# A change to a kernel

A Trainium2 kernel in raw Bass. Each change is traced through the code before it is run; then its result is given, and at the end why.

## The inputs

From the reference program:

~~~python
D_MODEL = 1024
BATCH = 1
SEQ = 512
DEPTH = 1
CHUNK = 64
BAND_CHUNKS = 9
ATTN_HEADS = 8
HEAD_DIM = 64
ATTN_WIDTH = ATTN_HEADS * HEAD_DIM
POOL_WINDOWS = (2, 4, 8, 16)
POOL_GROUPS = len(POOL_WINDOWS)
POOL_WIDTH = D_MODEL // 2
POOL_GROUP_DIM = POOL_WIDTH // POOL_GROUPS
MAX_REL_DIST = 256
N_REL = 2 * MAX_REL_DIST + 1
D_FF = 2816
CONV_WIDTH = 3
N_BRANCH = 2
IN_WIDTH = 3 * ATTN_WIDTH + POOL_WIDTH + N_BRANCH * D_MODEL
EPS = 1e-6
D_MIX = D_MODEL
D_PLE = 256
DA = D_MIX // 2
HA = 4
DA_V = DA // HA
DA_QK = DA_V // 2
DB = D_MIX - DA
HB = 16
DB_H = DB // HB
D_IN = 3 * DA + 3 * DB
GRID_W = 64
WIN_R = 8
WIN_C = 16
Q_COLS = 16
K_COLS = 32
ROPE_THETA = 10000.0
Q_BLOCK = 128
NEG = -1e30
N_GROUPS = 4
EXPERTS_PER_GROUP = 8
N_EXPERTS = N_GROUPS * EXPERTS_PER_GROUP
TOP_K = 2
D_EXPERT = 512
MOE_BLOCK = 128
_drawn_inputs = setup_inputs
def setup_inputs(seed=0):
    out = dict(first_inputs(seed))
    for name, value in second_inputs(seed + 1).items():
        if name != "x":
            out[name + "_2"] = value
    return out
def setup_inputs(seed=0):
    import zlib
    import numpy as np
    out = dict(_drawn_inputs(seed))
    spreads = {}
    factors = {'b_gate': 7.363,
     'rel_bias': 3.162,
     'conv_b': 3.314,
     'g_mix_2': 3.873,
     'g_qa_2': 4.955,
     'g_ka_2': 4.646,
     'lam_q1_2': 3.019,
     'g_sub_2': 5.012,
     'g_qb_2': 8.0,
     'g_kb_2': 8.0,
     'rpb_2': 5.716,
     'g_ffn_2': 3.219,
     'g_plg_2': 32.985,
     'g_ple_2': 35.725}
    for name, (base, spread) in spreads.items():
        noise = np.random.default_rng([zlib.crc32(name.encode()), seed]).standard_normal(out[name].shape)
        drawn = base * np.exp(spread * noise) if base else spread * noise
        out[name] = __import__('jax').numpy.asarray(drawn.astype(out[name].dtype))
    for name, factor in factors.items():
        out[name] = (out[name] * factor).astype(out[name].dtype)
    return out
~~~

## The kernel

This version passes the check below. Parts that the changes do not touch are left out, as marked.

~~~python
from collections import deque
from contextlib import ExitStack
import numpy as np
import concourse.bass as bass
from concourse import mybir
F32 = mybir.dt.float32
F32R = mybir.dt.float32r
I32 = mybir.dt.int32
ACT = mybir.ActivationFunctionType
ALU = mybir.AluOpType
AX = mybir.AxisListType.X
NTOK, D = 512, 1024
TT, KD = 4, 8
# ... lines 14 to 20 stand in the diff
A0 = 14336
NATILE = 6
NS_MOE = 7
NS_ONCE = 5
NE = 32
NPAIR = NE // 2
C = 64
EPS = 1e-6
# ... lines 29 to 44 left out
BIG = {"mix_post": 0, "ffn_post": 1024, "ple": 2048}
for _i, _n in enumerate(("mix_pre", "ffn_pre", "mix2", "ffn2", "plg")):
    BIG[_n] = 3072 + NROWS + 1024 * _i
# ... lines 48 to 61 left out
def unit_order():
    keys = [("in", i) for i in range(8)]
    for i in range(4):
        keys += [("ap", i), ("ga", i), ("gb", i)] if i else [("ga", 0), ("ap", 0), ("gb", 0)]
    keys += [("wo", i) for i in range(4)]
    for us, ds in ffn_order():
        for u in us:
            keys += [("uv", u), ("ug", u)]
        keys += [("dn", d) for d in ds]
# ... lines 71 to 81 stand in the diff
    return keys, ndense
def stagger(count, steps, gap=3):
# ... lines 84 to 89 left out
        self.filled, self.emptied, self.at, self.turn = [0] * 8, [0] * 8, {}, 0
    def put(self, key, banks=range(8), counted=True):
        b = banks[self.turn % len(banks)]
        self.turn += 1
        self.at[key] = (b, self.filled[b], self.emptied[b])
        self.filled[b] += counted
        self.emptied[b] += 1
class Steps:
    def __init__(self, sem):
        self.sem, self.n = sem, 0
    def mark(self, ins):
        ins.then_inc(self.sem, 1)
        self.n += 1
def build(nc, x_d, wd, w1_d, w3_d, w2_d, cols_d, rows_d, cst_d, wr_d, wpg_d, pT_d, tb_d, nb_d, out_d):
    with ExitStack() as ctx:
        def sb(name, shape, dt=F32):
            return ctx.enter_context(nc.sbuf_tensor(name, shape, dt))
        def sem(name):
            return ctx.enter_context(nc.semaphore(name))
# ... lines 109 to 111 left out
        rowb = sb("rowb", [128, D])
# ... lines 113 to 117 left out
        with ExitStack() as s:
            junk = s.enter_context(nc.sbuf_tensor("junk", [128, 2, D], mybir.dt.bfloat16))
        spare = sb("spare", [128, D + 16])
        def overlay(name, o, *shape, dt=F32R):
            with ExitStack() as s:
                if o:
                    s.enter_context(nc.sbuf_tensor(name + "_before", [128, o], F32))
                return s.enter_context(nc.sbuf_tensor(name, [128, *shape], dt))
# ... lines 126 to 132 left out
        S = overlay("S", A0 + 8192, TT, 4 * C)
# ... lines 134 to 141 left out
        M = sb("M", [128, M_SZ])
# ... lines 143 to 154 left out
        def mem(o, *shape):
            n = int(np.prod(shape))
            assert o + n <= M_SZ, (o, shape)
            v = M[:, o:o + n]
            if len(shape) == 2:
                v = v.rearrange("p (a b) -> p a b", a=shape[0])
            if len(shape) == 3:
                v = v.rearrange("p (a b c) -> p a b c", a=shape[0], b=shape[1])
            return v
        def region(o, *shape):
            return mem(R0 + o, *shape)
        def area(o, *shape):
            return mem(A0 + o, *shape)
        o_st = [0]
        def stat(n=1):
            a = st[:, o_st[0]:o_st[0] + n]
            o_st[0] += n
            assert o_st[0] <= 1760
            return a
# ... lines 174 to 178 left out
        d_ident, d_cst, d_cols, d_wpg, d_rows, d_rowb, d_wr, d_pT = (
            sem(n) for n in ("d_ident", "d_cst", "d_cols", "d_wpg", "d_rows", "d_rowb", "d_wr", "d_pT"))
# ... lines 181 to 183 left out
        act_own, dve_own, pool_own = (Steps(sem(n)) for n in ("act_own", "dve_own", "pool_own"))
# ... lines 185 to 196 left out
            sem(n) for n in ("q_spread", "n_neg", "n_exp", "n_norm", "n_pv", "no_hi"))
        o_sq, o_ms, o_sqrt, o_norm, o_hi = (sem(n) for n in ("o_sq", "o_ms", "o_sqrt", "o_norm", "o_hi"))
# ... lines 199 to 205 stand in the diff
        for t in range(TT):
            if t == 2:
# ... lines 208 to 218 left out
        for hp, at in ((1, (4, 5, 6, 7)), (2, (8, 9, 10, 12)), (3, (16, 17, 18, 19))):
            weave_in(("q", hp), *at[:2])
            weave_in(("k", hp), *at[2:])
        for g, at in enumerate(((13, 14), (20, 21), (22, 23), (24, 25))):
# ... lines 223 to 269 left out
        for what in ("h0", "h1", "t0", "hv", "t1"):
# ... lines 271 to 326 left out
        for t in range(TT):
            for h in range(2):
                ps.put(("o2", t, h))
        for t in range(TT):
            for h in range(2):
# ... lines 332 to 345 stand in the diff
                return [("gx", g, kp) for kp in kps if g < NPAIR // 2]
# ... lines 347 to 353 stand in the diff
            MOE += steps_of(p, 0) + gather(0) + scatter(i - 2, 5) + steps_of(p, 1) + scatter(i - 2, 6, 7)
# ... lines 355 to 377 stand in the diff
        for n in range(4):
            for t in range(TT):
                ps.put(("pg", n, t))
        def claim(e, key):
            b, _, emptied = ps.at[key]
            if emptied:
                e.wait_ge(out_of[b], emptied)
            return bank[b], full[b]
        def filled(e, key):
            b, n, _ = ps.at[key]
            e.wait_ge(full[b], n + 1)
            return bank[b], out_of[b]
        def held(key):
            b = ps.at[key][0]
            return bank[b], out_of[b]
        def fills_of(key):
            return full[ps.at[key][0]]
        def taken(e, key):
            b, _, n = ps.at[key]
            e.wait_ge(out_of[b], n + 1)
        keys, NDENSE = unit_order()
        unit = {key: n for n, key in enumerate(keys)}
# ... lines 400 to 433 left out
        for what, *at in MOE:
# ... lines 435 to 441 stand in the diff
        for hp, i in enumerate((0, 3, 5, 6)):
# ... lines 443 to 453 left out
        for g, (_, u) in enumerate(QK):
# ... lines 455 to 459 left out
        for key in [("wo", 0), ("in2", 0), ("in2", 2), ("in2", 4)]:
# ... lines 461 to 477 left out
        def unit_ready(e, n):
            e.wait_ge(w_ready[slot_of[n]], 16 * (slot_round[n] + 1))
# ... lines 480 to 487 left out
        def split_act(e, n):
            hi, _ = split_bufs(n)
            unit_ready(e, n)
            e.activation(hi[:, :], slots[slot_of[n]], ACT.Copy).then_inc(split_hi_done, 1)
        def split_dve(e, n):
            hi, lo = split_bufs(n)
            e.wait_ge(split_hi_done, split_index(n) + 1)
            e.tensor_tensor(lo[:, :], slots[slot_of[n]], hi[:, :], ALU.subtract).then_inc(split_lo_done, 1)
# ... lines 496 to 500 left out
        def split_ready(e, key):
            e.wait_ge(split_lo_done, split_index(unit[key]) + 1)
# ... lines 503 to 513 left out
        NORM_ST = [[[stat(), stat(), stat()] for _ in range(TT)] for _ in range(5)]
        eps = con("eps")
# ... lines 516 to 519 left out
        def load_gain(e, R):
            o = BIG[GAIN_OF[R]]
            e.dma_start(GAIN[R][:, :], rows_d[:, o:o + D].to_broadcast([128, D])).then_inc(d_gain, 16)
        def norm_act(e, R, t, s):
            ss, sq, r = NORM_ST[R][t]
            if s == 0:
                if R == 0:
                    e.wait_ge(d_x[t], 16)
                    e.wait_ge(d_ident, 16)
                if R in (1, 2):
                    e.wait_ge(xadd, 4 * (R - 1) + t + 1)
                if R == 3:
                    taken(e, ("o2", t, 0))
                    taken(e, ("o2", t, 1))
                act_own.mark(e.activation(junk[:, 0, :], X[:, t, :], ACT.Square, accum_out=ss))
                e.wait_ge(act_own.sem, act_own.n)
                e.activation(sq, ss, ACT.Sqrt, scale=1.0 / D, bias=eps).then_inc(n_sqrt, 1)
            if s == 3 and R != 3:
                for h in range(2):
                    b, _ = filled(e, ("n", R, t, h))
                    e.activation(HTH[ht_place(t, h)], b[:, :].rearrange("p (k n) -> p k n", k=4), ACT.Copy).then_inc(n_hi, 1)
            if s == 3 and R == 3:
                b, empties = filled(e, ("n", 3, t, 0))
                e.activation(XNT[ht_place(t, 0)], b[:, :].rearrange("p (k n) -> p k n", k=4), ACT.Copy).then_inc(empties, 1)
        def norm_dve(e, R, t, s):
            ss, sq, r = NORM_ST[R][t]
# ... lines 546 to 556 left out
            if s == 4 and R != 3:
                for h in range(2):
                    b, empties = held(("n", R, t, h))
                    e.wait_ge(n_hi, 2 * (NORM_N[R] + t) + h + 1)
                    e.tensor_tensor(HTL[ht_place(t, h)], b[:, :].rearrange("p (k n) -> p k n", k=4), HTH[ht_place(t, h)],
                                    ALU.subtract).then_inc(empties, 1)
            if s == 3 and R == 3:
                b, empties = filled(e, ("n", 3, t, 1))
# ... lines 565 to 574 stand in the diff
            for h in range(2):
                b, fills = claim(e, ("n", R, t, h))
# ... lines 577 to 583 left out
        RES_ST = [[[stat(2), stat(), stat(), stat()] for _ in range(TT)] for _ in range(2)]
# ... lines 585 to 587 left out
        def res_act(e, Q, t, s):
            ss2, m1, sq, r = RES_ST[Q][t]
            if s == 0 and Q == 0:
                for h in range(2):
                    b, _ = filled(e, ("wo", t, h))
                    e.activation(junk[:, 1, h * 512:(h + 1) * 512], b[:, :], ACT.Square, accum_out=ss2[:, h:h + 1]).then_inc(r_sq, 1)
                e.wait_ge(r_sq, 2 * t + 2)
                act_own.mark(e.activation(m1, ss2[:, 1:2], ACT.Identity, scale=1.0 / D, bias=eps))
                e.wait_ge(act_own.sem, act_own.n)
                e.activation(sq, ss2[:, 0:1], ACT.Sqrt, scale=1.0 / D, bias=m1).then_inc(r_sqrt, 1)
            if s == 0 and Q == 1:
# ... lines 599 to 601 left out
                e.wait_ge(act_own.sem, act_own.n)
                e.activation(sq, ss2[:, 0:1], ACT.Sqrt, scale=1.0 / D, bias=eps).then_inc(r_sqrt, 1)
        def res_dve(e, Q, t, s):
            ss2, m1, sq, r = RES_ST[Q][t]
            tmp = res_tmp(Q, t)
            if s == 0 and Q == 0:
                e.wait_ge(d_rowb, 16)
# ... lines 609 to 613 left out
            if s == 0 and Q == 1:
                for h in range(2):
# ... lines 616 to 618 left out
                    e.tensor_tensor(FACC[:, t, at], b[:, :], FACC[:, t, at], ALU.add).then_inc(empties, 1)
                e.wait_ge(d_rowb, 32)
# ... lines 621 to 624 left out
                e.tensor_tensor(tmp, FACC[:, t, :], rowb[:, :], ALU.mult).then_inc(r_y, 1)
            if s == 1:
# ... lines 627 to 634 left out
                e.scalar_tensor_tensor(out=X[:, t, :], in0=tmp, scalar=r, in1=X[:, t, :], op0=ALU.mult,
                                       op1=ALU.add).then_inc(xadd, 1)
        def gemm3_T(e, key, n0, out, fills, hi, lo, k0=0):
# ... lines 638 to 680 left out
        def evac_act(e, dst, key, scale=None):
            b, empties = filled(e, key)
            e.activation(dst, b[:, :], ACT.Copy, **({} if scale is None else {"scale": scale})).then_inc(empties, 1)
        def evac_dve(e, dst, key, scale=None):
# ... lines 685 to 708 left out
        def load_row(e, name):
            o = BIG[name]
            e.dma_start(rowb[:, :], rows_d[:, o:o + D].to_broadcast([128, D])).then_inc(d_rowb, 16)
# ... lines 712 to 805 left out
        SUMS, pl = [spare[:, 0:528], rowb[:, 0:528]], spare[:, 528:1040]
# ... lines 807 to 848 left out
        def att_act(e):
            e.wait_ge(split_lo_done, NS)
            for i in range(len(ATT) + 3):
                if i < len(ATT):
# ... lines 853 to 857 left out
                    e.activation(P_BUF[i % 3][:, 0:nk], SC[i % 2][:, 0:nk], ACT.Exp, bias=nm,
                                 accum_out=rs).then_inc(a_exp, 1)
# ... lines 860 to 964 left out
        def gate_act(e):
# ... lines 966 to 970 left out
            for i in range(4):
                if i:
                    next_split_act(e, ("ap", i))
                for q, name in enumerate(("ga", "gb")):
                    for j in range(2):
# ... lines 976 to 979 left out
                        e.activation(gate_buf(i, q, j), b[:, :], ACT.Sigmoid,
                                     bias=col("b_gate", 8 * q + 2 * i + j)).then_inc(empties, 1)
# ... lines 982 to 1232 left out
        QK_ST = [[stat(8) for _ in range(3)] for x in range(8)]
        QB_ST = [[stat(64) for _ in range(3)] for G in (2, 3)]
# ... lines 1235 to 1276 left out
        def qk_act(e):
            for G in (0, 1, None):
                u = 4 if G is None else 2 * G
                next_split_act(e, ("in2", u))
                for n in range(TT + 1):
# ... lines 1282 to 1289 left out
                    if n and G is not None:
                        x = 4 * G + n - 1
                        ss, sq, r = QK_ST[x]
# ... lines 1293 to 1297 left out
        def qk_turn_act(e, x):
# ... lines 1299 to 1303 left out
            scale = (0.125, 1.0, gq, col("g_kb"))[G]
            e.activation(dst[:, :, t * 128:(t + 1) * 128], b[:, :].rearrange("p (k n) -> p k n", k=4), ACT.Copy,
                         scale=scale).then_inc(empties, 1)
# ... lines 1307 to 1339 left out
        def qk_scale_dve(e, x):
            G, t = x // 4, x % 4
            ss, sq, r = QK_ST[x]
# ... lines 1343 to 1413 left out
        def woven_dve(e, key):
# ... lines 1415 to 1417 left out
            ss = QB_ST[G - 2][0]
            e.tensor_reduce(ss[:, 16 * t:16 * t + 16], SQ[0].rearrange("p (h d) -> p h d", h=16), AX, ALU.add).then_inc(h_ms, 1)
        def qb_root_act(e, G):
            ss, sq, r = QB_ST[G - 2]
            e.wait_ge(h_ms, 4 * G + 4)
            e.activation(sq, ss, ACT.Sqrt, scale=1.0 / 32, bias=eps).then_inc(h_sqrt, 1)
        def qb_scale_dve(e, G):
            ss, sq, r = QB_ST[G - 2]
# ... lines 1426 to 1441 left out
        OA_ST = [stat(16) for _ in range(3)]
# ... lines 1443 to 1509 left out
        def oa_root_act(e, hs):
            ss, sd, r = OA_ST
# ... lines 1512 to 1514 left out
        def oa_scale_dve(e, n, hs):
            ss, sd, r = OA_ST
# ... lines 1517 to 1710 left out
        def nbr_exp_act(e, i):
# ... lines 1712 to 1715 left out
            for g in range(4):
                e.activation(N_P[i % 3][:, g, :], N_SC[i % 2][:, g, :], ACT.Exp, bias=nm[:, g:g + 1],
                             accum_out=rs[:, g:g + 1]).then_inc(n_exp, 1)
        def nbr_act(e):
            taken(e, ("do", 3))
            for i in range(len(NBR) + 3):
# ... lines 1722 to 1736 left out
                if i >= 3 and NBR[i - 3][1] == 3:
                    hg = NBR[i - 3][0]
                    e.wait_ge(n_pv, i - 2)
                    for jj in range(4):
                        b, _ = held(("no", hg))
                        e.activation(catR[0][:, 4 + hg, :, 16 * jj:16 * jj + 16],
                                     b[:, jj * 128:(jj + 1) * 128].rearrange("p (r c) -> p r c", c=16),
                                     ACT.Copy).then_inc(no_hi, 1)
                if 2 <= i <= len(NBR) + 1:
# ... lines 1746 to 1748 left out
                    for half in range(2):
                        b, empties = filled(e, ("nt", j, half))
                        e.activation(N_PT[j % 2][:, 4 * half:4 * half + 4, :], b[:, :].rearrange("p (g q) -> p g q", g=4),
                                     ACT.Copy).then_inc(empties, 1)
# ... lines 1753 to 1768 left out
        def nbr_dve(e):
            for i in range(len(NBR) + 3):
                if i < len(NBR):
                    nbr_score_dve(e, i)
                if 1 <= i <= len(NBR):
# ... lines 1774 to 1778 left out
                    e.tensor_tensor(P, P, rr.unsqueeze(2).to_broadcast([128, 4, 256]), ALU.mult).then_inc(n_norm, 1)
# ... lines 1780 to 1797 left out
        def out2_pe(e):
# ... lines 1799 to 1810 left out
                route_logits_pe(e, t)
# ... lines 1812 to 1823 stand in the diff
            e.tensor_tensor(dst, b[:, :], dst, ALU.add).then_inc(empties, 1)
        def out2_dve(e):
# ... lines 1826 to 1832 stand in the diff
                norm_dve(e, 3, t, s)
        def out2_pool(e):
# ... lines 1835 to 1846 stand in the diff
                if before == "nbr":
# ... lines 1848 to 1850 left out
                elif before == "out2":
                    filled(e, ("o2", 3, 1))
                elif before < NDENSE:
                    e.wait_ge(split_lo_done, before + 1)
# ... lines 1855 to 1860 stand in the diff
            a = rt_at[0][:, rt_at[1]:rt_at[1] + n]
# ... lines 1862 to 1867 left out
        GL = L[:, :, 0:4]
        gm, gt, gn, goh = rt4(4), rt4(4, 4), rt4(4), rt4(4, 4)
        prod, el, el2, s8, PRE = rt4(4, 32), rt4(4, 8), rt4(4, 8), rt4(4, 8), rt4(4, 32)
        m1, t1, n1, oh1 = rt4(4), rt4(4, 8), rt4(4), rt4(4, 8)
        m2, t2, n2, oh2 = rt4(4), rt4(4, 8), rt4(4), rt4(4, 8)
        mc, cm, nx = rt4(1), rt4(7), rt4(1)
        ge_, gs, gg = rt4(4, 4), rt4(4), rt4(4)
        df, e2_, wa, wb = rt4(4), rt4(4), rt4(4), rt4(4)
# ... lines 1876 to 1878 left out
        def per_token(a, n):
# ... lines 1880 to 1885 stand in the diff
            b, fills = claim(e, ("rl", t))
# ... lines 1887 to 1891 left out
        def route_pe(e):
            b, fills = claim(e, "rlt")
            for t in range(TT):
# ... lines 1895 to 1910 stand in the diff
            dve_own.mark(e.tensor_tensor(t, src, per_token(mx, n), ALU.is_equal))
            e.wait_ge(dve_own.sem, dve_own.n)
            dve_own.mark(e.scalar_tensor_tensor(out=t, in0=t, scalar=-100.0, in1=iota[:, 0:n].unsqueeze(1).to_broadcast([128, 4, n]),
                                                op0=ALU.mult, op1=ALU.add))
# ... lines 1915 to 1919 left out
        def route_dve(e):
# ... lines 1921 to 1945 left out
            for t in range(1, TT):
                e.wait_ge(dve_own.sem, dve_own.n)
                c = e.tensor_tensor(PRE[:, t, :], PRE[:, t - 1, :], SEL[:, t, :], ALU.add)
# ... lines 1949 to 1954 stand in the diff
            e.tensor_reduce(mc, b[:, 128:160], AX, ALU.max).then_inc(empties, 1)
# ... lines 1956 to 1961 stand in the diff
            e.wait_ge(dve_own.sem, dve_own.n)
            e.tensor_copy(nex_i[:, :], nx[0:1, :])
        def weights_act(e):
            e.wait_ge(rt_wexp_in, 1)
            e.activation(ge_, ge_, ACT.Exp).then_inc(rt_wexp, 1)
# ... lines 1967 to 1974 stand in the diff
            dve_own.mark(e.reciprocal(gg, gs))
            e.wait_ge(rt_wexp, 2)
            dve_own.mark(e.tensor_scalar(wa, e2_, 1.0, None, ALU.add))
            e.wait_ge(dve_own.sem, dve_own.n)
            dve_own.mark(e.reciprocal(wa, wa))
# ... lines 1980 to 1989 left out
            for t in range(TT):
                c = e.tensor_tensor(by_group(W32, t), w8[:, t, :].unsqueeze(1).to_broadcast([128, 4, 8]),
                                    goh[:, t, :].unsqueeze(2).to_broadcast([128, 4, 8]), ALU.mult)
            c.then_inc(rt_w32, 1)
        XET = [area(22528 + 2048 * i, 8, 256) for i in range(2)]
        Sw = area(9216, 4, 4 * C)
        SG = [area(19456 + 512 * i, 512) for i in range(2)]
# ... lines 1997 to 2005 stand in the diff
            return slots[slot_of[unit[key]]].rearrange("p (k n) -> p k n", k=k)
        def sc_done(e, p):
            filled(e, ("sc", scat_of[p], 3, 1))
        def moe_pe(e):
            for what, *at in MOE:
                if what == "gx":
                    gather_pe(e, *at)
                if what == "gs":
                    p, = at
                    b, fills = claim(e, ("gs", p))
                    e.wait_ge(m_sw, p // 2 + 1)
# ... lines 2017 to 2021 left out
                if what == "tu":
                    p, = at
                    b, fills = claim(e, ("tu", p))
                    taken(e, ("h3", p))
# ... lines 2026 to 2028 left out
                if what == "down":
# ... lines 2030 to 2037 stand in the diff
                e.wait_ge(n_keep_lo, 4)
            b, fills = claim(e, ("gx", g, kp))
            e.wait_ge(m_s, g + 1)
            for kk in range(2):
                k = 2 * kp + kk
# ... lines 2043 to 2082 left out
        def scatter_pe(e, i, t, h):
# ... lines 2084 to 2088 left out
            b, fills = claim(e, ("sc", i, t, h))
            for p in SCAT[i]:
                for q, Y in enumerate((YH, YL)):
# ... lines 2092 to 2110 stand in the diff
                    b, empties = filled(e, ("gx", g, kp))
                    if g >= 2:
                        filled(e, ("h3", 2 * g - 3))
                    e.activation(XET[g % 2][:, 2 * kp:2 * kp + 2, :].rearrange("p k n -> p (k n)"), b[:, :],
                                 ACT.Copy).then_inc(empties, 1)
# ... lines 2116 to 2121 left out
                if what == "down" and at[1] == 1:
                    p = at[0]
                    taken(e, ("gs", p))
                    if p >= 3:
                        sc_done(e, p - 3)
# ... lines 2127 to 2150 stand in the diff
                    e.tensor_scalar(ST[p % 6][:, :], b[:, :], 0.0, None, ALU.is_gt).then_inc(empties, 1)
                if what == "up" and at[0] == 3 and at[2] == 1:
# ... lines 2153 to 2164 left out
                if what == "down" and at[1] == 1:
                    p = at[0]
                    for h in range(2):
# ... lines 2168 to 2170 left out
                        e.scalar_tensor_tensor(out=YL[p % 3][cut], in0=b[:, :], scalar=WC[p], in1=YH[p % 3][cut], op0=ALU.mult,
                                               op1=ALU.subtract).then_inc(empties, 1)
                if what == "sc":
                    i, t, h = at
                    dst = X[:, t, h * 512:(h + 1) * 512]
# ... lines 2176 to 2186 stand in the diff
            else:
                filled(e, ("gx", g - 1, 3))
                e.wait_ge(m_sw, g)
            for t in range(TT):
# ... lines 2191 to 2210 stand in the diff
                    e.wait_ge(m_s, g + 1)
                    if g == 0:
                        e.wait_ge(rt_w32, 1)
                    else:
                        filled(e, ("gs", 2 * g - 1))
                    for t in range(TT):
# ... lines 2217 to 2230 stand in the diff
                first_loads_sp(e)
                for n in range(2, NDENSE - 2):
                    load_dense(e, n)
# ... lines 2234 to 2239 stand in the diff
                proj_pool(e)
                att_pool(e)
                gate_pool(e)
                wo_pool(e)
                ffn_pool(e)
                ffn_end_pool(e)
                qk_pool(e)
                dif_pool(e)
                nbr_pool(e)
                out2_pool(e)
                moe_pool(e)
            @block.scalar
            def _(e):
                pre_act(e)
                proj_act(e)
                att_act(e)
                gate_act(e)
                wo_act(e)
                ffn_act(e)
                ffn_end_act(e)
                qk_act(e)
                dif_act(e)
                nbr_act(e)
                out2_act(e)
                route_act(e)
                moe_act(e)
            @block.vector
            def _(e):
                pre_dve(e)
                proj_dve(e)
                att_dve(e)
                gate_dve(e)
                wo_dve(e)
                ffn_dve(e)
                ffn_end_dve(e)
                qk_dve(e)
                dif_dve(e)
                nbr_dve(e)
                out2_dve(e)
                route_dve(e)
                moe_dve(e)
            @block.tensor
            def _(e):
                pre_pe(e)
                proj_pe(e)
                att_pe(e)
                gate_pe(e)
                wo_pe(e)
                ffn_pe(e)
                qk_pe(e)
                dif_pe(e)
                nbr_pe(e)
                out2_pe(e)
                route_pe(e)
                moe_pe(e)
        overflow(nc, sem, nex_i, (w1_d, w3_d, w2_d), area, X, (XSH, XSL), OS, RK, W32, iota, col, bank, ident)
# ... lines 2296 to 2312 left out
        def end_act(e):
            for t, s in stagger(TT, 5, 2):
                if t == 3 and s == 0:
# ... lines 2316 to 2321 stand in the diff
                    split_act(e, unit["plg", n + 2])
                b, empties = filled(e, ("pg", n, t))
# ... lines 2324 to 2326 left out
        def end_dve(e):
            for t, s in stagger(TT, 5, 2):
                if t == 3 and s == 1:
# ... lines 2330 to 2335 stand in the diff
                cs, tmp = slice(n * 256, (n + 1) * 256), TMP[i % 3]
                taken(e, ("pg", n, t))
                dve_own.mark(e.tensor_tensor(tmp[:, 0:256], tmp[:, 0:256], PN[:, t, cs], ALU.mult))
# ... lines 2339 to 2344 stand in the diff
                    e.wait_ge(g_sum, i + 1)
                    e.dma_start(out_d[t * 128:(t + 1) * 128, n * 256:(n + 1) * 256],
                                TMP[i % 3][:, 256:512]).then_inc(d_out[i % 3], 16)
                for i in range(3):
                    e.wait_ge(d_out[i], 16 * len(range(i, 16, 3)))
            @block.scalar
            def _(e):
                end_act(e)
            @block.vector
            def _(e):
                end_dve(e)
            @block.tensor
            def _(e):
                end_pe(e)
def overflow(nc, sem, nex_i, w_d, area, X, XS, S, RK, W32, iota, col, bank, ident):
# ... lines 2360 to 2367 left out
        sem(n) for n in ("o_init", "o_load", "o_own", "o_sel", "o_gath", "o_xe", "o_hid", "o_silu", "o_hd", "o_turn", "o_hT",
                         "o_second", "o_y", "o_scat", "o_add"))
# ... lines 2370 to 2380 left out
    def round_dve(e):
# ... lines 2382 to 2396 left out
        e.tensor_tensor(Sw, S[:, :, :], wc.unsqueeze(2).to_broadcast([128, 4, C]), ALU.mult).then_inc(o_sel, 1)
# ... lines 2398 to 2405 left out
        for i, (t, h) in enumerate(PLACES):
            dst = X[:, t, h * 512:(h + 1) * 512]
            e.wait_ge(o_scat, i + 1)
            e.tensor_tensor(dst, bank[7][:, :], dst, ALU.add).then_inc(o_add, 1)
        e.wait_ge(o_add, len(PLACES))
    def round_act(e):
# ... lines 2412 to 2415 left out
        e.activation(SwT[0:C, :], bank[1][0:C, :], ACT.Copy).then_inc(o_xe, 1)
# ... lines 2417 to 2453 left out
        def _(e):
            e.memset(rnd, float(C)).then_inc(o_init, 1)
            e.wait_ge(o_init, 1)
# ... lines 2457 to 2461 left out
                def _(e):
                    e.memset(cnt, 0.0).then_inc(o_own, 1)
                    e.wait_ge(o_own, 1)
# ... lines 2465 to 2468 left out
                    def _(e):
                        round_sp(e, ei)
                    @block.scalar
                    def _(e):
                        round_act(e)
                    @block.vector
                    def _(e):
                        round_dve(e)
                    @block.tensor
                    def _(e):
                        round_pe(e)
# ... lines 2480 to 2482 left out
                def _(e):
                    e.tensor_scalar(rnd, rnd, float(C), None, ALU.add).then_inc(o_own, 1)
                    e.wait_ge(o_own, 1)
# ... lines 2486 to 2556 left out
def kernel(**inputs):
# ... lines 2558 to 2561 left out
    for name, a in _layout({k: np.asarray(v) for k, v in inputs.items()}).items():
        a = np.ascontiguousarray(a)
        arrays[f"in_{name}"] = a
        args.append(nc.dram_tensor(f"in_{name}", a.shape, mybir.dt.from_np(a.dtype), kind="ExternalInput").ap())
# ... lines 2566 to 2569 left out
~~~

## The check

Each version is built for the chip and then run in the instruction-level simulator with its race detector on. The run must end, and the outputs must be finite and agree with the reference within bounds. A version can fail by a data race, a semaphore race, a deadlock, NaN or inf, wrong values, a read of memory that it has not written, or a refusal by the build. The simulator fills memory that was never written with NaN and refuses most reads of bytes that still belong to an earlier tile.

## Change 1, to the kernel above

~~~diff
--- before.py
+++ after.py
@@ -14,7 +14,7 @@
 UNIT = 2048
 NS = 4
 NSPLIT = 3
-M_SZ = 42560
+M_SZ = 43072
 SPLIT0 = NS * UNIT
 HT0 = SPLIT0 + NSPLIT * 2 * UNIT
 R0 = HT0 + 8192
@@ -71,11 +71,10 @@
     keys += [("in2", i) for i in range(12)]
     keys += [("out2", i) for i in OUT2]
     ndense = len(keys)
+    keys.append(("ple", 0))
     for p in range(NPAIR + 1):
         if p < NPAIR:
             keys += [("e", w, e, kh) for w in (1, 3) for kh in range(2) for e in (2 * p, 2 * p + 1)]
-        if p == NPAIR:
-            keys.append(("ple", 0))
         if p:
             keys += [("e", 2, e, kh) for kh in range(2) for e in (2 * p - 2, 2 * p - 1)]
     keys += [("plg", i) for i in range(4)]
@@ -199,7 +198,9 @@
         rt_sel, rt_pre, rt_wexp_in, rt_wexp, rt_w32, rt_done = (
             sem(n) for n in ("rt_sel", "rt_pre", "rt_wexp_in", "rt_wexp", "rt_w32", "rt_done"))
         m_s, m_sw, m_yh = sem("m_s"), sem("m_sw"), sem("m_yh")
-        pl_sq, pl_ms, pl_sqrt = sem("pl_sq"), sem("pl_ms"), sem("pl_sqrt")
+        pl_sqrt, d_pn = sem("pl_sqrt"), sem("d_pn")
+        d_ple = [sem(f"d_ple{t}") for t in range(TT)]
+        ple_d = nc.dram_tensor("ple_raw", (NTOK, D), F32).ap()
         g_sig, g_sum = sem("g_sig"), sem("g_sum")
         ps = Psum()
         six = range(6)
@@ -332,14 +333,14 @@
                 ps.put(("n", 3, t, h))
         for t in range(TT):
             ps.put(("rl", t))
-        for key in ("rlt", "rk"):
+        for key in ("rlt", ("pl", 0, 0), ("pl", 0, 1), ("pl", 1, 0), "rk", ("pl", 1, 1), ("pl", 2, 0)):
             ps.put(key)
         def steps_of(p, n):
             return [[("up", 1, p, 0), ("up", 1, p, 1)], [("up", 3, p, 0), ("up", 3, p, 1)],
                     [("down", p - 1, 0), ("down", p - 1, 1)] if p else []][n]
         def scatter(k, *pieces):
             return [("sc", k, n // 2, n % 2) for n in pieces if k >= 0]
-        MOE = [("one_hot", 0)] + [("gx", 0, kp) for kp in range(4)]
+        MOE = [("one_hot", 0)] + [("gx", 0, kp) for kp in range(4)] + [("pl", 2, 1)]
         for i in range(NPAIR // 2):
             p, g = 2 * i, i + 1
             def gather(*kps):
@@ -347,7 +348,7 @@
             turned = [("gs", 2 * g), ("gs", 2 * g + 1)] if g < NPAIR // 2 else []
             nxt = [("one_hot", g + 1)] if g + 1 < NPAIR // 2 else []
             if i == 0:
-                MOE += steps_of(0, 0) + steps_of(0, 1) + [("gs", 0), ("gs", 1), ("one_hot", 1), ("tu", 0)]
+                MOE += steps_of(0, 0) + [("pl", 3, 0)] + steps_of(0, 1) + [("pl", 3, 1), ("gs", 0), ("gs", 1), ("one_hot", 1), ("tu", 0)]
                 MOE += steps_of(1, 0) + gather(0) + steps_of(1, 1) + gather(1) + steps_of(1, 2) + gather(2, 3) + turned
                 MOE += [("tu", 1)] + nxt
                 continue
@@ -355,23 +356,17 @@
             MOE += steps_of(p, 2) + gather(1) + [("tu", p)]
             MOE += steps_of(p + 1, 0) + scatter(i - 1, 0, 1) + gather(2) + steps_of(p + 1, 1) + gather(3) + scatter(i - 1, 2)
             MOE += steps_of(p + 1, 2) + scatter(i - 1, 3, 4) + turned + [("tu", p + 1)] + nxt
-            if g + 1 == NPAIR // 2:
-                MOE.append(("load_pT",))
-        MOE += [("ple",)] + scatter(6, 5, 6, 7) + scatter(7, *range(8)) + steps_of(NPAIR, 2) + scatter(8, *range(8))
+        MOE += scatter(6, 5, 6, 7) + scatter(7, *range(8)) + steps_of(NPAIR, 2) + scatter(8, *range(8))
         SCAT = [[2 * i, 2 * i + 1] for i in range(7)] + [[14], [15]]
         scat_of = {p: k for k, pairs in enumerate(SCAT) for p in pairs}
         for what, *at in MOE:
-            if what in ("gx", "gs", "tu", "sc"):
+            if what in ("gx", "gs", "tu", "sc", "pl"):
                 ps.put((what, *at))
             if what == "up" and at[2] == 0:
                 ps.put((f"h{at[0]}", at[1]))
             if what == "down" and at[1] == 0:
                 ps.put(("y2", at[0], 0))
                 ps.put(("y2", at[0], 1))
-            if what == "ple":
-                for t in range(TT):
-                    for h in range(2):
-                        ps.put(("pl", t, h))
         for t in range(TT):
             for h in range(2):
                 ps.put(("n", 4, t, h))
@@ -435,7 +430,7 @@
             if what in ("up", "down"):
                 for key in units_of(what, at):
                     leave(key)
-            if what == "ple":
+            if (what, *at) == ("pl", 3, 1):
                 leave(("ple", 0))
         assert len(slot_of) == len(keys)
         read_by, nused = {}, 0
@@ -565,10 +560,12 @@
                 e.tensor_copy(XNT[ht_place(t, 1)], b[:, :].rearrange("p (k n) -> p k n", k=4)).then_inc(empties, 1)
         def keep_act(e, t):
             e.wait_ge(n_scaled, 4 * 3 + t + 1)
-            filled(e, ("o2", 3, 1))
+            filled(e, ("o2a", 3, 1))
             e.activation(XSH[:, t, :], norm_xs(3, t), ACT.Copy).then_inc(n_keep_hi, 1)
-        def keep_pool(e, t):
+        def keep_dve(e, t):
             e.wait_ge(n_keep_hi, t + 1)
+            if t == 2:
+                filled(e, ("o2", 3, 1))
             e.tensor_tensor(XSL[:, t, :], norm_xs(3, t), XSH[:, t, :], ALU.subtract).then_inc(n_keep_lo, 1)
         def norm_pe(e, R, t):
             e.wait_ge(n_scaled, 4 * R + t + 1)
@@ -1812,12 +1809,13 @@
             norm_pe(e, 3, 3)
             for t in range(2, TT):
                 route_logits_pe(e, t)
-        NORM3 = [(0, 0), (0, 1), (1, 0), (1, 1), (0, 3), (2, 0), (2, 1), (1, 3), (3, 0), (2, 3), (3, 1), (3, 3)]
         def out2_act(e):
-            for t, s in NORM3:
-                norm_act(e, 3, t, s)
-            for t in range(TT):
-                keep_act(e, t)
+            for t, s in ((0, 0), (1, 0), (0, 3), (0, "keep"), (2, 0), (1, 3), (1, "keep"), (3, 0), (2, 3), (2, "keep"), (3, 3),
+                         (3, "keep")):
+                if s == "keep":
+                    keep_act(e, t)
+                else:
+                    norm_act(e, 3, t, s)
         def out2_add(e, name, t, h):
             dst = X[:, t, h * 512:(h + 1) * 512]
             b, empties = filled(e, (name, t, h))
@@ -1826,7 +1824,11 @@
             for t in range(TT):
                 for h in range(2):
                     taken(e, ("o2a", t, h))
-            for t, s in NORM3:
+            for t, s in ((0, 0), (0, 1), (1, 0), (1, 1), (0, 3), (0, "keep"), (2, 0), (2, 1), (1, 3), (1, "keep"), (3, 0), (2, 3),
+                         (3, 1), (3, 3), (2, "keep"), (3, "keep")):
+                if s == "keep":
+                    keep_dve(e, t)
+                    continue
                 if s == 0:
                     for h in range(2):
                         out2_add(e, "o2", t, h)
@@ -1835,12 +1837,12 @@
             taken(e, ("no", 3))
             e.wait_ge(n_pv, len(NBR))
             load_gain(e, 3)
-            for t in range(TT):
-                keep_pool(e, t)
+            for k in range(2):
+                e.dma_start(pT[k], pT_d[:, k, :]).then_inc(d_pT, 16)
             for h in range(2):
                 filled(e, ("n", 3, 3, h))
             e.wait_ge(n_keep_lo, TT)
-            load_row(e, "ple")
+            load_gain(e, 4)
         def expert_loads(e):
             for n in range(NDENSE, len(keys)):
                 before = slot_after[n]
@@ -1855,6 +1857,7 @@
                 else:
                     unit_read(e, keys[before])
                 e.dma_start(slots[slot_of[n]], source(keys[n])).then_inc(w_ready[slot_of[n]], 16)
+        pT = (mem(42560, 512), spare[:, 512:1024])
         rt_at = [area(26624, 1600), 0]
         def rt4(*shape):
             n = int(np.prod(shape))
@@ -1880,6 +1883,11 @@
             return a.unsqueeze(2).to_broadcast([128, 4, n])
         def by_group(v, t):
             return v[:, t, :].rearrange("p (g e) -> p g e", g=4)
+        def ple_loads(e):
+            filled(e, ("h3", NPAIR - 1))
+            for t in range(TT):
+                e.wait_ge(d_ple[t], 16)
+                e.dma_start(PN[:, t, :], ple_d[t * 128:(t + 1) * 128, :]).then_inc(d_pn, 16)
         def route_logits_pe(e, t):
             if t == 0:
                 e.wait_ge(d_wr, 16)
@@ -1895,16 +1903,25 @@
                 taken(e, ("rl", t))
                 m = e.transpose(b[:, t * 36:(t + 1) * 36], LT[0:36, t * 128:(t + 1) * 128], ident[0:36, 0:36])
             m.then_inc(fills, 1)
+            for at in ((0, 0), (0, 1), (1, 0)):
+                ple_pe(e, *at)
             b, fills = claim(e, "rk")
             e.wait_ge(rt_sel, 1)
             e.matmul(b[:, 0:128], con("tri"), flat(SEL), start=True, stop=False)
             e.wait_ge(rt_pre, 1)
             e.matmul(b[:, 32:128], con("ones"), flat(PRE[:, 0:3, :]), start=False, stop=True)
             e.matmul(b[:, 128:160], con("ones"), PRE[:, 3, :], start=True, stop=True).then_inc(fills, 1)
+            for at in ((1, 1), (2, 0)):
+                ple_pe(e, *at)
         def route_act(e):
             for t in range(TT):
                 b, empties = filled(e, ("rl", t))
                 e.activation(LT[0:36, t * 128:(t + 1) * 128], b[0:36, 0:128], ACT.Copy).then_inc(empties, 1)
+            for at in ((0, 0), (0, 1), (1, 0)):
+                ple_act(e, *at)
+            weights_act(e)
+            for at in ((1, 1), (2, 0)):
+                ple_act(e, *at)
         def first_max(e, src, n, mx, t, mn, oh):
             dve_own.mark(e.tensor_reduce(mx, src, AX, ALU.max))
             e.wait_ge(dve_own.sem, dve_own.n)
@@ -1949,6 +1966,8 @@
                 if t < 3:
                     dve_own.mark(c)
             c.then_inc(rt_pre, 1)
+            e.tensor_tensor(ge_, GL, per_token(gm, 4), ALU.subtract).then_inc(rt_wexp_in, 1)
+            e.tensor_tensor(df, m2, m1, ALU.subtract).then_inc(rt_wexp_in, 1)
             b, empties = filled(e, "rk")
             dve_own.mark(e.scalar_tensor_tensor(out=flat(RK), in0=b[:, 0:128], scalar=1.0, in1=flat(SEL), op0=ALU.add,
                                                 op1=ALU.mult))
@@ -1956,6 +1975,7 @@
             e.wait_ge(dve_own.sem, dve_own.n)
             e.tensor_scalar(flat(RK), flat(RK), -1.0, None, ALU.add).then_inc(rt_done, 1)
             taken(e, "rk")
+        def rounds_dve(e):
             dve_own.mark(e.tensor_scalar(cm, con("thr")[:, 0:7], mc, None, ALU.is_lt))
             e.wait_ge(dve_own.sem, dve_own.n)
             dve_own.mark(e.tensor_reduce(nx, cm, AX, ALU.add))
@@ -1967,8 +1987,6 @@
             e.wait_ge(rt_wexp_in, 2)
             e.activation(e2_, df, ACT.Exp).then_inc(rt_wexp, 1)
         def weights_dve(e):
-            e.tensor_tensor(ge_, GL, per_token(gm, 4), ALU.subtract).then_inc(rt_wexp_in, 1)
-            e.tensor_tensor(df, m2, m1, ALU.subtract).then_inc(rt_wexp_in, 1)
             e.wait_ge(rt_wexp, 1)
             dve_own.mark(e.tensor_reduce(gs, ge_, AX, ALU.add))
             e.wait_ge(dve_own.sem, dve_own.n)
@@ -1997,9 +2015,10 @@
         HD = [area(20480 + 512 * i, 512) for i in range(2)]
         hT = [area(21504 + 512 * i, 512) for i in range(2)]
         WC = [stat() for _ in range(NPAIR)]
-        pT = area(8192, 2, 512)
+        STAGE = [area(o, 1024) for o in (12288, 10240, 11264, 12288)]
+        PLE_ROW = area(3072, 1024)
         PN = area(22528, 4, 1024)
-        PL_ST = [[stat(2), stat(), stat(), stat(), stat()] for _ in range(TT)]
+        PL_ST = [[stat(), stat(), stat()] for _ in range(TT)]
         def by_expert(v, t):
             return v[:, t, :].rearrange("p (e s) -> p e s", e=4)
         def unit_w(key, k):
@@ -2030,8 +2049,8 @@
                     down_pe(e, *at)
                 if what == "sc":
                     scatter_pe(e, *at)
-                if what == "ple":
-                    ple_pe(e)
+                if what == "pl":
+                    ple_pe(e, *at)
         def gather_pe(e, g, kp):
             if (g, kp) == (0, 0):
                 e.wait_ge(n_keep_hi, 4)
@@ -2092,19 +2111,30 @@
                     m = e.matmul(b[:, :], ST[p % 6][:, t * 128:(t + 1) * 128], Y[p % 3][:, h * 512:(h + 1) * 512],
                                  start=(p == SCAT[i][0] and q == 0), stop=(p == SCAT[i][-1] and q == 1))
             m.then_inc(fills, 1)
-        def ple_pe(e):
-            unit_ready(e, unit["ple", 0])
-            e.wait_ge(d_pT, 16)
+        def ple_pe(e, t, h):
+            if t == h == 0:
+                unit_ready(e, unit["ple", 0])
+                e.wait_ge(d_pT, 32)
             w = unit_w(("ple", 0), 2)
-            for t in range(TT):
-                for h in range(2):
-                    b, fills = claim(e, ("pl", t, h))
-                    for k in range(2):
-                        m = e.matmul(b[:, :], pT[:, k, t * 128:(t + 1) * 128], w[:, k, h * 512:(h + 1) * 512],
-                                     start=(k == 0), stop=(k == 1))
-                    m.then_inc(fills, 1)
+            b, fills = claim(e, ("pl", t, h))
+            for k in range(2):
+                m = e.matmul(b[:, :], pT[k][:, t * 128:(t + 1) * 128], w[:, k, h * 512:(h + 1) * 512], start=(k == 0), stop=(k == 1))
+            m.then_inc(fills, 1)
+        def ple_act(e, t, h):
+            b, empties = filled(e, ("pl", t, h))
+            if t == h == 0:
+                filled(e, ("o2", 3, 1))
+            if t == 1 and h == 0:
+                for n in range(TT):
+                    filled(e, ("rl", n))
+            if t == 3 and h == 0:
+                e.wait_ge(d_ple[0], 16)
+            e.activation(STAGE[t][:, h * 512:(h + 1) * 512], b[:, :], ACT.Copy).then_inc(empties, 1)
+        def ple_pool(e, t):
+            for h in range(2):
+                taken(e, ("pl", t, h))
+            e.dma_start(ple_d[t * 128:(t + 1) * 128, :], STAGE[t]).then_inc(d_ple[t], 16)
         def moe_act(e):
-            weights_act(e)
             for what, *at in MOE:
                 if what == "gx":
                     g, kp = at
@@ -2127,24 +2157,20 @@
                     for h in range(2):
                         b, _ = filled(e, ("y2", p, h))
                         e.activation(YH[p % 3][:, h * 512:(h + 1) * 512], b[:, :], ACT.Copy, scale=WC[p]).then_inc(m_yh, 1)
-                if what == "ple":
-                    for t in range(TT):
-                        ss2, ss, ms, sq, r = PL_ST[t]
-                        for h in range(2):
-                            b, _ = filled(e, ("pl", t, h))
-                            e.activation(junk[:, 0, h * 512:(h + 1) * 512], b[:, :], ACT.Square,
-                                         accum_out=ss2[:, h:h + 1]).then_inc(pl_sq, 1)
-                        e.wait_ge(pl_ms, t + 1)
-                        e.activation(sq, ms, ACT.Sqrt).then_inc(pl_sqrt, 1)
+                if what == "pl":
+                    ple_act(e, *at)
         def moe_dve(e):
             for what, *at in MOE:
                 if what == "one_hot":
                     one_hot_dve(e, *at)
                     if at[0] == 0:
                         weights_dve(e)
+                        rounds_dve(e)
                 if what == "gs":
                     p, = at
                     b, empties = filled(e, ("gs", p))
+                    if p in (0, 2, 4):
+                        e.wait_ge(d_ple[1 + p // 2], 16)
                     e.tensor_reduce(WC[p], b[:, :], AX, ALU.add)
                     if p >= 6:
                         sc_done(e, p - 6)
@@ -2176,11 +2202,6 @@
                     b, empties = filled(e, ("sc", i, t, h))
                     taken(e, ("sc", i - 1, t, h) if i else ("o2", t, h))
                     e.tensor_tensor(dst, b[:, :], dst, ALU.add).then_inc(empties, 1)
-                if what == "ple":
-                    e.wait_ge(d_rowb, 48)
-                    filled(e, ("h3", NPAIR - 1))
-                    for t in range(TT):
-                        ple_dve(e, t)
         def one_hot_dve(e, g):
             if g == 0:
                 e.wait_ge(rt_done, 1)
@@ -2191,20 +2212,9 @@
                 a = e.tensor_tensor(by_expert(S, t), iota.unsqueeze(1).to_broadcast([128, 4, C]),
                                     RK[:, t, 4 * g:4 * g + 4].unsqueeze(2).to_broadcast([128, 4, C]), ALU.is_equal)
             a.then_inc(m_s, 1)
-        def ple_dve(e, t):
-            ss2, ss, ms, sq, r = PL_ST[t]
-            e.wait_ge(pl_sq, 2 * t + 2)
-            dve_own.mark(e.tensor_tensor(ss, ss2[:, 0:1], ss2[:, 1:2], ALU.add))
-            e.wait_ge(dve_own.sem, dve_own.n)
-            e.tensor_scalar(ms, ss, 1.0 / D, EPS, ALU.mult, ALU.add).then_inc(pl_ms, 1)
-            e.wait_ge(pl_sqrt, t + 1)
-            dve_own.mark(e.reciprocal(r, sq))
-            e.wait_ge(dve_own.sem, dve_own.n)
-            for h in range(2):
-                b, empties = held(("pl", t, h))
-                e.scalar_tensor_tensor(out=PN[:, t, h * 512:(h + 1) * 512], in0=b[:, :], scalar=r,
-                                       in1=rowb[:, h * 512:(h + 1) * 512], op0=ALU.mult, op1=ALU.mult).then_inc(empties, 1)
         def moe_pool(e):
+            for t in range(2):
+                ple_pool(e, t)
             for what, *at in MOE:
                 if what == "one_hot":
                     g, = at
@@ -2217,14 +2227,8 @@
                         a = e.tensor_tensor(by_expert(Sw, t), by_expert(S, t),
                                             W32[:, t, 4 * g:4 * g + 4].unsqueeze(2).to_broadcast([128, 4, C]), ALU.mult)
                     a.then_inc(m_sw, 1)
-                if what == "ple":
-                    taken(e, ("pl", 3, 0))
-                    taken(e, ("pl", 3, 1))
-                    load_gain(e, 4)
-                if what == "load_pT":
-                    filled(e, ("gx", 7, 3))
-                    e.wait_ge(m_sw, 8)
-                    e.dma_start(pT, pT_d).then_inc(d_pT, 16)
+                if what == "pl" and at[1] == 1:
+                    ple_pool(e, at[0])
         with nc.Block() as block:
             @block.sync
             def _(e):
@@ -2234,6 +2238,7 @@
                 dif_sp(e)
                 nbr_sp(e)
                 expert_loads(e)
+                ple_loads(e)
             @block.gpsimd
             def _(e):
                 first_loads_pool(e)
@@ -2316,6 +2321,12 @@
                     split_act(e, unit["plg", 0])
                 norm_act(e, 4, t, s)
             split_act(e, unit["plg", 1])
+            e.wait_ge(d_pn, 16 * TT)
+            for t in range(TT):
+                ss, sq, r = PL_ST[t]
+                act_own.mark(e.activation(junk[:, 0, :], PN[:, t, :], ACT.Square, accum_out=ss))
+                e.wait_ge(act_own.sem, act_own.n)
+                e.activation(sq, ss, ACT.Sqrt, scale=1.0 / D, bias=eps).then_inc(pl_sqrt, 1)
             for i, (n, t) in enumerate(OUT):
                 if t == 3 and n < 2:
                     unit_read(e, ("plg", n))
@@ -2330,6 +2341,15 @@
                     split_dve(e, unit["plg", 0])
                 norm_dve(e, 4, t, s)
             split_dve(e, unit["plg", 1])
+            e.wait_ge(d_rowb, 48)
+            for t in range(TT):
+                ss, sq, r = PL_ST[t]
+                e.wait_ge(pl_sqrt, t + 1)
+                dve_own.mark(e.reciprocal(r, sq))
+                e.wait_ge(dve_own.sem, dve_own.n)
+                dve_own.mark(e.scalar_tensor_tensor(out=PN[:, t, :], in0=PN[:, t, :], scalar=r, in1=PLE_ROW, op0=ALU.mult,
+                                                    op1=ALU.mult))
+            e.wait_ge(dve_own.sem, dve_own.n)
             for i, (n, t) in enumerate(OUT):
                 if t == 3 and n < 2:
                     split_dve(e, unit["plg", n + 2])
@@ -2339,6 +2359,10 @@
                 e.wait_ge(dve_own.sem, dve_own.n)
                 e.tensor_tensor(tmp[:, 256:512], tmp[:, 0:256], X[:, t, cs], ALU.add).then_inc(g_sum, 1)
         with nc.Block() as block:
+            @block.gpsimd
+            def _(e):
+                o = BIG["ple"]
+                e.dma_start(PLE_ROW, rows_d[:, o:o + D].to_broadcast([128, D])).then_inc(d_rowb, 16)
             @block.sync
             def _(e):
                 for i, (n, t) in enumerate(OUT):
~~~

### Trace

1. The diff in order:
   - `M_SZ` goes from 42560 to 43072 floats.
   - Key `("ple", 0)` moves to the first place after the dense keys.
   - New semaphores `d_pn` and `d_ple[0..3]`, and DRAM scratch `ple_raw`; `pl_sq` and `pl_ms` go.
   - PSUM puts for `("pl", t, h)` move into routing and early `MOE`; the `leave` of the ple slot follows `("pl", 3, 1)`.
   - `keep_act` waits on `o2a`; the XSL subtraction moves from Pool to DVE.
   - `out2_pool` loads `pT` in two halves, then `load_gain(e, 4)` in place of `load_row(e, "ple")`.
   - `pT` moves to `mem(42560, 512)` and `spare[:, 512:1024]`.
   - `rt_wexp_in` producers and `weights_act` move earlier; `rounds_dve` is split off.
   - Raw PLE products go PSUM, `STAGE`, `ple_raw`, `PN`.
   - The norm of PLE moves to the end block, with `PLE_ROW` at `area(3072, 1024)`.

2. Space. M grows by 2048 bytes a partition, to 172288 bytes. The full total cannot be formed because most `sb` lines are left out. `mem(42560, 512)` ends at 43072, which meets the assert. `PL_ST` shrinks from 24 to 12 columns.

3. Does `pT[1]` collide with `junk`? `junk` is allocated in a nested stack that closes, so `spare` begins at the same address. `junk[:, 0, :]` covers bytes 0 to 2047 and `junk[:, 1, :]` covers 2048 to 4095. `spare[:, 512:1024]` is bytes 2048 to 4095, which is only `junk[:, 1, :]`. The norm squares write `junk[:, 0, :]`; the printed writer of half 1 is `res_act` for Q 0, long before `wait_ge(n_pv, len(NBR))` on Pool. The halves are disjoint in the new lifetime. `pT[0]` is fresh space.

4. `pT` count: two DMAs add 16 each to `d_pT`, and `ple_pe` waits for 32 before its first matmul. The Trainium skill's DMA page says only the full count shows that data has landed; 32 is the full sum.

5. PSUM turns. Numbering from `("n", 3, 0, 0)` as 0: rl is 8 to 11, rlt 12, pl00 13, pl01 14, pl10 15, rk 16, pl11 17, pl20 18, gx 19 to 22, pl21 23. Eight banks give predecessors 5, 6, 7 for the first three pl pieces, all norm banks, and 8, 9, 10 for rk, pl11, pl20. gx02 follows pl00 and pl21 follows pl10. From rl 2 on PE issues in exactly that order, and every predecessor is drained by ACT or DVE work which does not need the new fill.

6. Could routing deadlock? ACT drains rl 0 to 3, then pl00, pl01, pl10, and then runs `weights_act`. That waits for `rt_wexp_in` 1 and 2, incremented by DVE after `rt_pre` and before `filled(e, "rk")`. DVE needs only rlt by then. PE reaches rk with `rt_sel` and `rt_pre`, then pl11 and pl20. No cycle arises. `gm`, `m1` and `m2` have been passed by the `dve_own` waits in the PRE loop, so the moved subtractions do not read unfinished values.

7. `STAGE` reuse. Regions are 12288 to 13311 (t 0 and 3), 10240 to 11263 (t 1), 11264 to 12287 (t 2). They match six 512-float blocks, apparently the ST blocks (the definition is left out). DVE waits `d_ple[1]` at gs 0, `d_ple[2]` at gs 2 and `d_ple[3]` at gs 4, before tu 0, tu 2 and tu 4. ACT waits `d_ple[0]` before pl(3,0). Thus a store has finished reading before each overwrite, if ST starts at 10240.

8. Are those waits reachable? Pool stores t 0 and 1 before its `MOE` loop, t 2 after one_hot 0, and t 3 at `("pl", 3, 1)`, which stands before `("gs", 0)`. Pool's one_hot 1 stands behind it. gs 2 and gs 4 come later on DVE. Each store waits `taken` for both halves, so ACT's writes have completed.

9. Older tenants of `STAGE`: ACT has waited for all four rl fills in `route_act` before pl00, so PE has finished the router's reads of `XNT` and all `o2` matmuls. A remaining question is `norm_xs(3, t)`, which DVE still reads in `keep_dve` for tiles 2 and 3 while ACT may write `STAGE[0]`. Nothing printed makes ACT wait `n_keep_lo`. The placement of `norm_xs` is left out, so this stays a risk rather than a finding.

10. Keep steps. `XSH` is written after `o2a`; `XSL` tile 2 waits for `o2` (3,1). The split area ends at `area` 6144. If XSL begins at 4096, tile 2 begins exactly there, where the HT area starts. The placement lines are left out, but the guard fits that boundary. On DVE, `filled(e, ("o2", 3, 1))` comes after `out2_add` for tile 3, so it cannot block.

11. `load_gain(e, 4)` used to wait for the last `pl` to be taken, that is, for the last read of `rowb` by `ple_dve`. It now stands where the ple row was loaded, after n(3,3) fills and `n_keep_lo`. `rowb` no longer holds the ple row, so the removed wait loses its purpose if GAIN[4] lies there; the definition is left out.

12. Slots. Key ple takes one of seven slots until `("pl", 3, 1)`. Pair 0 needs eight units, four of which leave in `steps_of(0, 0)`. SP then waits for the ple read only for a later key. Reading pl(3,1) needs no unit behind it.

13. DRAM round trip: `ple_loads` waits `d_ple[t]` at 16 before reading `ple_raw`, one store per semaphore. That is the completion wait the Trainium skill asks for between dependent DMAs. `PN` covers 22528 to 26623, exactly the two XET buffers, and `filled(e, ("h3", 15))` shows the last gather read finished. ACT waits `d_pn` 64, all four loads.

14. End block. ACT squares PN, waits `act_own`, then increments `pl_sqrt`; DVE waits it, computes `r`, and scales PN in place, then waits `dve_own` before the output loop. `d_rowb` reaches 48 through the third load, now into `PLE_ROW`; no other printed load adds to it. Scaling by 1/D with `eps` in the Sqrt equals the old formula.

15. `PLE_ROW` is M 17408 to 18431. Its former tenants, gather operands, end with the block and overflow. It also lies in the standard third split buffer. The plg splits wait for plg n before n+2, which suggests two buffers of their own, as seven MoE slots reach 14336; that mapping and TMP are left out.

16. No printed line yields a fault. The riskiest new access is the ACT write into `STAGE`, closed against stores and later ST writes by the `d_ple` waits and against `XNT` by the rl fills. The residual doubts are the unseen places of `norm_xs`, plg splits and GAIN. The forecast is a pass, with a race as the main alternative.

Verdict before the run: it passes the check (chance of passing: 71 in 100).

### Result

The version passed the check. It also gave the right result on a Trainium2 chip.

## Why change 1 passed

A near version failed with a data race:

~~~text
RaceCondition: Single-core race (core 0)
READ(M) without proper synchronization with prior op WRITE(M) that updates d_pn to 16, but this READ only waited on d_pn >= 0. The prior op is SDMA packets on HWDGE queue of SP (qSPDynamicHW) engines 0,1,2,3,4,5,6,7,8,9,10,11,12,13,14,15 (#281 on engine 0).
Prior Instruction I-618 :  SP DMACopy wait:S[d_ple0]>=16 out=[dt.float32@M_set+36864:[[43072, 128], [1, 1024]]] in=[dt.float32@ple_raw_set:[[1024, 128], [1, 1024]]] queue=qSPDynamicHW mode=Copy oob_is_err=True cce_op=AluOpType.bypass single_packet=False ant_dge_precooked=True  update:S[d_pn]+=16
[cut]
~~~

From that version to this one:

~~~diff
--- before.py
+++ after.py
@@ -2322,4 +2322,5 @@
                 norm_act(e, 4, t, s)
             split_act(e, unit["plg", 1])
+            e.wait_ge(d_pn, 16 * TT)
             for t in range(TT):
                 ss, sq, r = PL_ST[t]
@@ -2349,4 +2350,5 @@
                 dve_own.mark(e.scalar_tensor_tensor(out=PN[:, t, :], in0=PN[:, t, :], scalar=r, in1=PLE_ROW, op0=ALU.mult,
                                                     op1=ALU.mult))
+            e.wait_ge(dve_own.sem, dve_own.n)
             for i, (n, t) in enumerate(OUT):
                 if t == 3 and n < 2:
~~~

The raw PLE rows now return from DRAM: `ple_loads` on SP issues four DMAs into `PN`, each adding 16 to `d_pn`. ACT squares `PN` in the end block. Nothing else printed there makes ACT wait for those loads, because waiting on `d_ple[t]` proves only the store to `ple_raw`. The line that keeps it right is `e.wait_ge(d_pn, 16 * TT)` in `end_act`. It waits for 64, the full total of the four loads, so all four have landed. An intermediate count would not show this; that is the Trainium skill's DMA rule.

DVE is covered through ACT: it waits `pl_sqrt` at `t + 1` before it scales tile t in place.

The near version lacks that wait. It also lacks DVE's `e.wait_ge(dve_own.sem, dve_own.n)` after the scaling loop, which the printed message does not concern: it names `d_pn`. The message names the write at `M_set+36864`, which is 14336 + 22528, the start of `PN`, by I-618, the load of tile 0. It says that the read "only waited on d_pn >= 0". The reader is cut from the message; it is likely ACT's Square of `PN[:, 0, :]`.

The write side also holds. `ple_loads` first waits for `("h3", NPAIR - 1)`, after the last use of the `XET` buffers, and then for `d_ple[t]` at 16 before each load. The passing run and the correct chip result agree with this.

The trace in hindsight. The forecast was right. Steps 13 and 14 decided it: they follow `ple_raw` to `PN` and name ACT's wait for `d_pn` 64, the very wait whose absence raced. Step 16 ranked the `STAGE` writes as riskier.



Steps 7, 9, 10, 11 and 15 rested on left-out lines: the places of ST, `norm_xs`, XSL, GAIN[4], the plg splits and TMP. The pass shows that the detector found no race at any of them, so the open doubts of steps 9, 11 and 15 are settled for this version in the simulator. The space total left open in step 2 is settled by the build.

To carry over. When on-chip data is rerouted through a DRAM scratch, check both completions: the store's semaphore before the reload, and the full sum of the reload semaphore before the first engine read, even when that read stands in a later block.
